# A change to a kernel

A Trainium2 kernel in raw Bass. Each change is traced through the code before it is run; then its result is given, and at the end why.

## The inputs

From the reference program:

~~~python
D_MODEL = 1024
BATCH = 1
SEQ = 512
DEPTH = 2
GRID_W = 64
CTX_LEN = 256
N_MIXERS = 2
N_A_LAYERS = (DEPTH + 1) // 2
N_B_LAYERS = DEPTH // 2
CHUNK = 64
EPS = 1e-6
N_MOD = 6
A_HEADS = 8
A_DK = D_MODEL // 16
A_DV = D_MODEL // 8
A_PROJ = 2 * A_HEADS * A_DK + 2 * A_HEADS * A_DV + 4 * A_HEADS
CONV_W = 5
B_HEADS = 8
B_DK = D_MODEL // B_HEADS
B_DV = D_MODEL // B_HEADS
B_PROJ = 2 * B_HEADS * B_DK + 2 * B_HEADS * B_DV
ROPE_BASE = 10000.0
N_EXPERTS = 16
EXPERT_FF = D_MODEL
CAPACITY_FACTOR = 2
DEPTH_2 = 1
MIX_WIDTH = D_MODEL
DA_HEADS = 4
DA_QK_DIM = 64
DA_V_DIM = 2 * DA_QK_DIM
DA_WIDTH = DA_HEADS * DA_V_DIM
GLA_HEADS = 4
GLA_V_DIM = 64
GLA_K_DIM = GLA_V_DIM // 2
GLA_WIDTH = GLA_HEADS * GLA_V_DIM
GLA_GATE_RANK = 16
GLA_GATE_NORM = 16.0
GLA_CHUNK = 64
POOL_WINDOWS = (2, 4, 8, 16)
POOL_GROUPS = 4
POOL_WIDTH = MIX_WIDTH - DA_WIDTH - GLA_WIDTH
POOL_GROUP_DIM = POOL_WIDTH // POOL_GROUPS
DA_Q_COLS = DA_HEADS * 2 * DA_QK_DIM
DA_V_COLS = DA_WIDTH
def setup_inputs(seed=0):
    out = dict(first_inputs(seed))
    for name, value in second_inputs(seed + 1).items():
        if name != "x":
            out[name + "_2"] = value
    return out
def setup_inputs(seed=0):
    import zlib
    import numpy as np
    out = dict(_drawn_inputs(seed))
    spreads = {}
    factors = {'norm_mix_g': 4.553,
     'norm_ffn_g': 4.888,
     'mlstm_conv_b': 8.0,
     'mlstm_igate_b': 8.0,
     'mlstm_head_norm_g': 5.833,
     'ret_group_norm_g': 8.0,
     'lambda_vecs_2': 5.166,
     'gla_gate_b_2': 5.596}
    for name, (base, spread) in spreads.items():
        noise = np.random.default_rng([zlib.crc32(name.encode()), seed]).standard_normal(out[name].shape)
        drawn = base * np.exp(spread * noise) if base else spread * noise
        out[name] = jnp.asarray(drawn.astype(out[name].dtype))
    for name, factor in factors.items():
        out[name] = (out[name] * factor).astype(out[name].dtype)
    return out
~~~

## The kernel

This version passes the check below. Parts that the changes do not touch are left out, as marked.

~~~python
from contextlib import ExitStack
import numpy as np
import concourse.bass as bass
from concourse import mybir
F32 = mybir.dt.float32
U32 = mybir.dt.uint32
ACT = mybir.ActivationFunctionType
ALU = mybir.AluOpType
AX_X = mybir.AxisListType.X
P = 128
D = 1024
KT = D // P
LAT, CTX = 512, 256
TOK = LAT + CTX
LT, CT = LAT // P, CTX // P
# ... lines 16 to 25 left out
CHUNK_COLS = 256
FFN = 2816
DA_HEADS, DA_QK = 4, 64
GLA_HEADS, GLA_DK, GLA_DV, GLA_RANK, GLA_CHUNK = 4, 32, 64, 16, 64
# ... lines 30 to 68 left out
    def __init__(self, eng, sem, at=0):
        self.eng, self.sem, self.at = eng, sem, at
# ... lines 71 to 74 left out
class Kept:
    def __init__(self, nc, ctx):
        sb = lambda n, s: ctx.enter_context(nc.sbuf_tensor(n, s, F32))
# ... lines 78 to 89 left out
    def col(self, name, n=0):
        return self.vec[:, VEC_AT[name] + n, :]
    def cols(self, name, n):
        at = VEC_AT[name]
        return self.vec[:, at:at + n, 0]
def square_sums(ctx, nc, K, name, parts, ready, sq=None, pairs=False, open_end=False):
    if sq is None:
        sq = ctx.enter_context(nc.sbuf_tensor(f"{name}_sq", [P, 2, TOK], F32))
    def squares(act, sig, c=None):
# ... lines 99 to 119 left out
class Feed:
    SLOTS = 4
    def __init__(self, nc, ctx, name, layers, slots=None):
# ... lines 123 to 128 left out
        if slots is None:
            self.slots = ctx.enter_context(nc.sbuf_tensor(f"{name}_slots", [P, self.SLOTS, words], F32))
        self.sig = Signals(nc, name)
        self.landed = [self.sig[f"landed_{s}"] for s in range(self.SLOTS)]
        self.at = 0
# ... lines 134 to 140 left out
        at = g % self.SLOTS
# ... lines 142 to 147 left out
        at = self.at if layer is None else layer
# ... lines 149 to 155 left out
    def wait(self, eng, c, layer=None):
# ... lines 157 to 164 left out
        sb = lambda n, s: ctx.enter_context(nc.sbuf_tensor(f"{name}_{n}", s, F32))
        pb = lambda n, s: ctx.enter_context(nc.psum_tensor(f"{name}_{n}", s, F32))
        self.K, self.dram, self.sig, self.parts = K, dram, sig, parts
        self.w = sb("ada_w", [P, KT, D])
        self.row = sb("ada_row", [P, D // 4])
        self.ps, self.ps_t = pb("ada_ps", [P, 512]), pb("ada_pst", [P, 512])
    def products(self, pe, n, landed):
        sig = self.sig
# ... lines 173 to 187 left out
        sig, K = self.sig, self.K
        layer, part = self.parts[n]
        dve.wait_ge(sig["ada_turned"], n + 1)
        turned = self.ps_t[:, 0:2 * P].rearrange("p (b c r) -> p c b r", b=2, c=4)
        at = VEC_AT["ada_b"] + layer * 48 + part * KT
# ... lines 193 to 196 left out
        if part in (1, 4):
# ... lines 198 to 205 left out
class SideModulations(Modulations):
    PIECES = 4
    def __init__(self, nc, ctx, K, dram, sig, name, parts, room=None, rooms=None):
        sb = lambda n, s: ctx.enter_context(nc.sbuf_tensor(f"{name}_{n}", s, F32))
        self.K, self.dram, self.sig, self.parts = K, dram, sig, parts
        self.rooms = rooms or [(sb("ada_w", [P, 2, D])[:] if room is None else room).rearrange("p q (c n) -> p q c n", c=4)]
        self.row = sb("ada_row", [P, D // 4])
        self.bank = bank = ctx.enter_context(nc.psum_tensor(f"{name}_ada_ps", [P, 512], F32))
        self.ps, self.ps_t = bank[:, 0:256], bank[:, 256:512]
    def load(self, eng, m):
        r = m % len(self.rooms)
        if m >= len(self.rooms):
            eng.wait_ge(self.sig["ada_piece"], m - len(self.rooms) + 1)
        layer, part = self.parts[m // self.PIECES]
# ... lines 220 to 222 left out
    def piece(self, pe, m):
        sig = self.sig
        n, p = m // self.PIECES, m % self.PIECES
        r = m % len(self.rooms)
        pe.wait_ge(sig[f"ada_landed_{r}"], 16 * (m // len(self.rooms) + 1))
# ... lines 228 to 246 left out
        self.K, self.dram, self.sig, self.rooms = K, dram, Signals(nc, "late"), (sixth, last)
# ... lines 248 to 254 left out
        self.row, self.ps, self.ps_t = row, bank[:, 0:256], bank[:, 256:512]
    def tensor(self, pe):
        sig = self.sig
# ... lines 258 to 272 left out
        K = self.K
# ... lines 274 to 279 left out
def first_stage(nc, K, dram, prefetch):
    sig = Signals(nc, "first")
    with ExitStack() as ctx:
# ... lines 283 to 287 left out
        with nc.Block() as block:
# ... lines 289 to 299 left out
            def _(act):
# ... lines 301 to 312 left out
                act.activation(root, ps_c[:, 0:TT], ACT.Sqrt, bias=K.col("eps"), scale=1.0 / (32 * D)).then_inc(sig["root"], 1)
# ... lines 314 to 341 left out
class Seven:
    FIRST, LATER, SPREAD = (1, 2, 5, 6, 7, 3, 4), (1, 6, 5, 7, 2, 3, 4), (1, 5, 2, 6, 7, 3, 4)
    def __init__(self, nc, ctx, K, dram, name, feed, rhs, sums, evacuate, make=True, by_token=False, mods=(), on_scalar=None,
# ... lines 345 to 348 left out
        self.before = before
# ... lines 350 to 354 left out
        self.nc, self.K, self.feed, self.rhs, self.sums, self.evacuate = nc, K, feed, rhs, sums, evacuate
        self.make, self.by_token, self.mods, self.on_scalar = make, by_token, mods, on_scalar
        self.after, self.beside, self.limit, self.norm, self.awake, self.late = after, beside or {}, limit, norm, awake, late
# ... lines 358 to 364 left out
        self.sig = Signals(nc, name)
# ... lines 366 to 376 left out
        else:
            S = ctx.enter_context(nc.sbuf_tensor(f"{name}_s", [P, 2, 3, self.hk, self.width], F32))
            self.S = [S[:, half] for half in range(2)]
            keep = ctx.enter_context(nc.sbuf_tensor(f"{name}_keep", [P, 4, self.N], F32))[:]
        self.first, self.fifth, self.U, self.V = (keep[:, n] for n in range(4))
        self.ps = ps if ps is not None else ctx.enter_context(nc.psum_tensor(f"{name}_ps", [P, 7, 512], F32))
# ... lines 383 to 439 left out
        sig, feed, beside, limit = self.sig, self.feed, self.beside, self.limit
# ... lines 441 to 461 left out
        sig, apart, K = self.sig, self.apart, self.K
# ... lines 463 to 508 left out
        at = self.order(c).index(p)
        if (c, at) in self.piece_after:
# ... lines 511 to 528 left out
        sig, apart = self.sig, self.apart
# ... lines 530 to 552 left out
        sig, A = self.sig, self.A
# ... lines 554 to 565 left out
        sig, B = self.sig, lambda j, i: self.B(j, i, c)
# ... lines 567 to 575 left out
        sig, B, norm, per = self.sig, self.B, self.norm, self.per
        first, fifth, U, V = self.first, self.fifth, self.U, self.V
        bank, made = self.bank, self.made
# ... lines 579 to 666 left out
    for S in stages:
# ... lines 668 to 695 left out
    def __init__(self, K, segments, gain, shift, given=False, late=None):
        self.K, self.segments, self.gain, self.shift, self.given, self.late = K, segments, gain, shift, given, late
        self.tiles = segments[-1][1] // P
    def begin(self, nc, ctx, sig, name, ps, columns):
        self.sig, self.ps, self.columns = sig, ps, columns
        sb = lambda n, s: ctx.enter_context(nc.sbuf_tensor(f"{name}_{n}", s, F32))
# ... lines 702 to 706 left out
        K, sig = self.K, self.sig
# ... lines 708 to 718 left out
        K, sig = self.K, self.sig
# ... lines 720 to 734 left out
        K, sig, n = self.K, self.sig, self.tiles
# ... lines 736 to 753 left out
class LateDouble:
    items = 3
    def __init__(self, K, rhs, sums, once, scale, mean, s, diag):
        self.K, self.rhs, self.sums, self.once, self.scale = K, rhs, sums, once, scale
        self.mean, self.s, self.diag = mean, s, diag
    def begin(self, nc, ctx, sig, name):
        self.sig = sig
        self.bank = ctx.enter_context(nc.psum_tensor(f"{name}_norm_ps", [P, 512], F32))
# ... lines 762 to 765 left out
    def vector_begin(self, dve, sig=None):
        K, sig = self.K, self.sig
# ... lines 768 to 783 left out
    def tensor(self, pe, c, p):
        sig = self.sig
        for n, at in enumerate(((0, 4), (1, 5))):
            if (c, p) == at:
                pe.wait_ge(sig["late_diag"], n + 1)
                if n:
                    pe.wait_ge(sig["late_scale"], 1)
                pe.matmul(self.bank[:], self.K.ones[:], self.diag[:, n].rearrange("p t i -> p (t i)"), start=True,
                          stop=True).then_inc(sig["late_spread"], 1)
    def scalar_begin(self, act):
        act.wait_ge(self.sig["late_mean"], 1)
        act.activation(self.s, self.mean, ACT.Sqrt, bias=self.K.col("eps"), scale=1.0 / D).then_inc(self.sig["late_root"], 1)
# ... lines 796 to 799 left out
    def scalar(self, act, sig, c):
        if c < 2:
            act.wait_ge(sig["late_spread"], c + 1)
            act.activation((self.scale, self.once)[c], self.bank[:], ACT.Copy).then_inc(sig["late_scale"], 1)
    def vector(self, dve):
        pass
    def gpsimd(self, pool, sig, out):
        K = self.K
        pool.wait_ge(sig["late_scale"], 1)
# ... lines 809 to 815 left out
class LateNorm:
    SUMMED = KT - 2
    def __init__(self, K, gain, scale, root, diag, sq, ready):
        self.K, self.gain, self.scale, self.root, self.diag, self.sq, self.ready = K, gain, scale, root, diag, sq, ready
    def begin(self, nc, ctx, sig, name):
        self.sig = sig
        self.bank = ctx.enter_context(nc.psum_tensor(f"{name}_norm_ps", [P, 512], F32))
# ... lines 823 to 827 left out
        K, sig = self.K, self.sig
# ... lines 829 to 844 left out
        K, sig = self.K, self.sig
# ... lines 846 to 854 left out
        K, sig = self.K, self.sig
# ... lines 856 to 862 left out
    def scalar_scale(self, act):
        act.wait_ge(self.sig["late_spread"], 1)
        act.activation(self.scale, self.bank[:], ACT.Copy).then_inc(self.sig["late_scale"], 1)
class ScaledGate:
    def __init__(self, nc, ff, late, last):
        self.ff, self.late, self.last = ff, late, last
        self.sig = Signals(nc, "gate")
# ... lines 870 to 884 left out
    def gpsimd(self, pool, sig):
        self.late.sums(pool)
        pool.wait_ge(sig["late_scale"], 1)
# ... lines 888 to 903 left out
def modulated_norm(K, layer, part, segments, given=False, late=None):
    return Norm(K, segments, lambda r, k: K.gain[:, layer, part, r, k, :],
                lambda r, k: K.mod[:, layer, r, 3 * part * KT + k, :], given, late)
def sums_beside(ctx, nc, K, name, width, upto=KT):
# ... lines 908 to 935 left out
def route(nc, K, dram, layer, nt, streams, sorting, sorting_landed, ids, shift_rows, xs, xs_made, next_gather,
          prefetch, prefetch_into_h):
    name = f"route{layer}"
    T = nt * P
    sig = Signals(nc, name)
    router = K.router[:, layer]
    with ExitStack() as ctx:
        sb = lambda n, s, t=F32: ctx.enter_context(nc.sbuf_tensor(f"{name}_{n}", s, t))
# ... lines 944 to 955 left out
        at = len(streams) * KT * EXPERTS
# ... lines 957 to 964 left out
        at = (2 * LT + nt - LT) * GROUP
# ... lines 966 to 984 left out
        with nc.Block(no_gpsimd_drain=True) as block:
# ... lines 986 to 992 left out
            def _(pe):
# ... lines 994 to 1016 left out
                def turn_h(u):
                    tt, half = units[u]
# ... lines 1019 to 1062 left out
            def _(act):
# ... lines 1064 to 1071 left out
                for k in range(KT):
                    gain(k)
                    if k == KT // 2 - 1:
                        act.wait_ge(sig["columns"], 1)
                        act.activation(root[:], columns, ACT.Ln, bias=K.col("eps"), scale=1.0 / D).then_inc(sig["log"], 1)
# ... lines 1077 to 1082 left out
                for u, (tt, half) in enumerate(units):
# ... lines 1084 to 1089 left out
                    act.activation(h_tok[:, tt, half * 512:(half + 1) * 512], ps_t[:, u % 4], ACT.Copy,
                                   scale=root[:, tt:tt + 1]).then_inc(sig["h_copied"], 1)
                    if half:
                        act.wait_ge(sig["h_copied"], u + 1)
                        act.dma_start(by_rows("h_rows")[:, tt], h_tok[:, tt]).then_inc(sig["h_stored"], 16)
# ... lines 1095 to 1190 left out
    parts, at = [], 0
# ... lines 1192 to 1195 left out
class Experts:
    BESIDE = (((), (0, 1, 2), (3, 4, 11), (5, 6, 12)), ((0, 1, 2, 3, 4, 5, 6, 7, 8, 9, 14, -1), (10,), (11,), (12,)))
    def __init__(self, nc, K, dram, layer, room, slots, late=0):
        self.layer, self.room, self.SLOTS, self.dram = layer, room, slots, dram
        self.sig = Signals(nc, f"moe{layer}")
# ... lines 1201 to 1223 left out
        at = self.slot(n)
# ... lines 1225 to 1229 left out
        source, at = self.source[n], self.slot(n)
# ... lines 1231 to 1255 left out
    def load_rest(self, sp):
        early = [n % self.AHEAD for part in self.BESIDE[self.layer] for n in part]
# ... lines 1258 to 1263 left out
def experts_stage(nc, K, dram, layer, segments, W, then=None):
    nt = LT if len(segments) == 1 else TT
    both = nt == TT
# ... lines 1267 to 1276 left out
        sb = lambda n, s, t=F32: ctx.enter_context(nc.sbuf_tensor(f"{name}_{n}", s, t))
# ... lines 1278 to 1282 left out
        sig = W.sig
# ... lines 1284 to 1613 left out
                        dve.tensor_tensor(weigh[:, :, 1], K.cols("final_g", KT), K.cols("final_g", KT),
                                          ALU.mult).then_inc(sig["weigh"], 1)
                    if then:
                        dve.tensor_tensor(then.gains[:, :, 0], K.cols("final_g", KT), K.cols("attn_norm_g", KT),
                                          ALU.mult).then_inc(sig["then_gains"], 1)
# ... lines 1619 to 1693 left out
    sb = lambda n, s: ctx.enter_context(nc.sbuf_tensor(f"gates_{n}", s, F32))
# ... lines 1695 to 1698 left out
    ps = ctx.enter_context(nc.psum_tensor("gates_ps", [P, 1024], F32))
# ... lines 1700 to 1798 left out
    sig = Signals(nc, "v")
# ... lines 1800 to 1808 left out
        ps = ctx.enter_context(nc.psum_tensor("v_ps", [P, 3, 512], F32))
# ... lines 1810 to 1911 left out
def add_mask(dve, chunks, h):
# ... lines 1913 to 1917 left out
    ins.then_inc(sig["masked"], 1)
# ... lines 1919 to 1924 left out
def exps(act, chunks, gate_tok, h, d, tiles):
    sig, E = chunks["sig"], chunks["E"]
    act.wait_ge(sig["masked"], h + 1)
# ... lines 1928 to 1938 left out
def mlstm_attention(nc, K, dram, qk, v, o, gate_room, gate_tok, feed, o_slots, chunks):
    sig, E, W, decay = (chunks[n] for n in ("sig", "E", "W", "decay"))
    W1 = DV + 1
    STEPS = TT - 1
    PAIRS = HEADS // 2
    place = [[ORDER[d].index(t) for t in range(TT)] for d in range(2)]
    with ExitStack() as ctx:
# ... lines 1946 to 1949 left out
        state = room[:, TOK:TOK + 4 * STEPS * W1].rearrange("p (a d s c) -> p a d s c", a=2, d=2, s=STEPS)
# ... lines 1951 to 1971 left out
        with nc.Block() as block:
# ... lines 1973 to 1988 left out
            def _(pe):
# ... lines 1990 to 2010 left out
                def update(p, s):
# ... lines 2012 to 2014 left out
                    if n >= 1:
                        pe.wait_ge(sig["state"], n)
# ... lines 2017 to 2038 left out
                def outs(h, q):
# ... lines 2040 to 2049 left out
                    if q == 0:
                        pe.wait_ge(sig["q_scaled"], p + 1)
                        pe.wait_ge(sig["state"], STEPS * (p + 1))
# ... lines 2053 to 2157 left out
            def _(dve):
# ... lines 2159 to 2179 left out
                def grow(p, s):
# ... lines 2181 to 2184 left out
                    if s:
                        dve.wait_ge(sig["state"], n)
# ... lines 2187 to 2195 left out
                    ins.then_inc(sig["state"], 1)
# ... lines 2197 to 2258 left out
MLSTM_ROOMS = (3 * TOK, KT * (TOK + 6), TT * HEADS * (DV + 1), KT * TOK, Feed.SLOTS * KT * CHUNK_COLS)
# ... lines 2260 to 2372 left out
def retention_layer(nc, K, dram, W):
    SCALE = DV ** -0.5
    NT = 5 * P + 4
    with ExitStack() as ctx:
# ... lines 2377 to 2404 left out
        with ExitStack() as sub:
            s = sub.enter_context(nc.sbuf_tensor("rkv_s", [P, 2 * 3 * KT // 2 * CHUNK_COLS], F32))[:]
            keep = sub.enter_context(nc.sbuf_tensor("rkv_keep", [P, 4 * TOK // 2], F32))[:]
            rk = Seven(nc, sub, K, dram, "rk", feed, K.h, halves, add_into(k), rooms=(s[:, s.shape[1] // 2:], keep),
                       norm=modulated_norm(K, 1, 0, BOTH, given=True))
            rv = Seven(nc, sub, K, dram, "rv", feed, K.h, halves, evacuate_v, make=False, by_token=True, after=centre_behind,
                       rooms=(s, keep), prev=rk)
# ... lines 2412 to 2414 left out
        tables, words = K.sumsq[:, 0:NT], K.sumsq[:, NT:NT + 6 * 16]
        later, sooner, once, ahead, behind = (tables[:, n * P:(n + 1) * P] for n in range(5))
# ... lines 2417 to 2419 left out
        rooms = [t[:, :, LAT:TOK].rearrange("p (q c) n -> p q c n", q=2) for t in (K.x, K.h)]
        rsig = Signals(nc, "ret")
        with ExitStack() as sub:
# ... lines 2423 to 2430 left out
            def turn_and_log(dve, sig, c):
# ... lines 2432 to 2436 left out
                if c == 3:
# ... lines 2438 to 2441 left out
                    dve.wait_ge(rsig["tables"], 16)
# ... lines 2443 to 2446 left out
            def load_tables(sp, sig):
                sp.dma_start(tables, dram["ret_tables"]).then_inc(rsig["tables"], 16)
# ... lines 2449 to 2454 left out
            keep = sub.enter_context(nc.sbuf_tensor("rqg_keep", [P, 4 * LAT // 2], F32))[:]
# ... lines 2456 to 2458 left out
            rg = Seven(nc, sub, K, dram, "rg", feed, latents, tails(K), add_into(g), make=False, on_scalar=first, after=turn_q,
                       rooms=(s, keep), prev=rq,
# ... lines 2461 to 2464 left out
        with ExitStack() as sub:
# ... lines 2466 to 2469 left out
            state = feed.slots[:, 3].rearrange("p (b d s c) -> p b d s c", b=2, d=2, s=LT)
# ... lines 2471 to 2483 left out
            with nc.Block() as block:
# ... lines 2485 to 2489 left out
                def _(pe):
# ... lines 2491 to 2508 left out
                    def outer(h):
                        pe.wait_ge(sig["forth_out"], 2 * h + 2)
                        pe.wait_ge(sig["back_out"], 2 * h + 2)
                        if h:
                            pe.wait_ge(sig["grown"], 2 * LT * h)
# ... lines 2514 to 2518 left out
                    def mix(h):
# ... lines 2520 to 2526 left out
                        pe.wait_ge(sig["grown"], 2 * LT * (h + 1))
# ... lines 2528 to 2531 left out
                        mm.then_inc(sig["mixed"], 1)
# ... lines 2533 to 2566 left out
                def _(act):
# ... lines 2568 to 2589 left out
                    def square(h):
                        act.wait_ge(sig["mixed"], h + 1)
# ... lines 2592 to 2594 left out
                    def root(h):
# ... lines 2596 to 2598 left out
                        act.activation(rstd, ps_n[:], ACT.Ln, bias=K.col("eps"), scale=1.0 / DV).then_inc(sig["log"], 1)
# ... lines 2600 to 2625 left out
                def _(dve):
# ... lines 2627 to 2643 left out
                    def weigh(h):
                        dve.wait_ge(sig["scores"], h + 1)
                        if h >= 2:
                            dve.wait_ge(sig["mixed"], h - 1)
# ... lines 2648 to 2650 left out
                    def decay_q(h):
                        dve.wait_ge(sig["q_exp"], h + 1)
                        if h >= 2:
                            dve.wait_ge(sig["mixed"], h - 1)
# ... lines 2655 to 2659 left out
                    def grow(h):
                        dve.wait_ge(sig["outer"], h + 1)
                        if h >= 2:
                            dve.wait_ge(sig["mixed"], h - 1)
                        for s in range(LT):
                            for d in range(2):
# ... lines 2666 to 2668 left out
                                else:
                                    dve.wait_ge(sig["grown"], 2 * (LT * h + s) + d - 1)
# ... lines 2671 to 2673 left out
                                ins.then_inc(sig["grown"], 1)
# ... lines 2675 to 2725 left out
def hybrid_tables(nc, ctx, dram, mixed):
    sb = lambda n, s: ctx.enter_context(nc.sbuf_tensor(f"hyt_{n}", s, F32))
    NB = 5 * P
    T = {"w_lr": sb("w_lr", [P, KT, 32]), "gla_gate_w": sb("gate_w", [P, P]), "keep": sb("keep", [P, LAT]),
         "causal": sb("causal", [P, P]), "heads": sb("heads", [P, GLA_HEADS * GLA_DV]), "reverse": sb("reverse", [P, P]),
         "spread": sb("spread", [P, 4, 32]), "back": sb("back", [P, 3, P]), "rel_bias": sb("rel", [32, DA_HEADS])}
    T["pool_w"] = sb("pool_w", [P, 2, P])
    flat = mixed[:].rearrange("p k t -> p (k t)")
    T["bucket"], T["never"], T["by_dist"] = flat[0:32, 0:NB], flat[0:DA_HEADS, NB:2 * NB], flat[0:DA_HEADS, 2 * NB:3 * NB]
    T["slanted"] = mixed[:, 4:8]
    def load(pool, sig):
        for n in ("w_lr", "bucket", "rel_bias", "never", "gla_gate_w", "spread", "back", "reverse", "keep", "causal", "heads"):
            dst = T[n] if n in ("bucket", "never") else T[n][:]
            pool.dma_start(dst, dram[n]).then_inc(sig["tables"], 16)
# ... lines 2740 to 2747 left out
def hybrid_mixers(nc, K, dram, feed, f, v, mixed, T, sig, rooms):
    H, C, PAD = DA_HEADS, GLA_CHUNK, 16
    N, W, NB = LAT // C, GLA_HEADS * GLA_DV, 5 * P
    units = [(h, i) for h in range(H) for i in (range(LT) if h < H - 1 else reversed(range(LT)))]
    NUM = len(units)
    with ExitStack() as ctx:
        sb = lambda n, s: ctx.enter_context(nc.sbuf_tensor(f"hym_{n}", s, F32))
        s = rooms[0].rearrange("p (n a t) -> p n a t", n=3, a=2)
        bias = rooms[1].rearrange("p (h t) -> p h t", h=H)
        wt = rooms[2].rearrange("p (u t c) -> p u t c", u=2, t=LT)
# ... lines 2758 to 2762 left out
        ua, ub = sb("ua", [P, 2, PAD + LAT]), sb("ub", [P, 2, PAD + LAT])
        ps = ctx.enter_context(nc.psum_tensor("hym_ps", [P, 8, 512], F32))
# ... lines 2765 to 2772 stand in the diff
        gla_sq = (to_end, b)
        qk_sq = lambda u: s[:, u // 2, u % 2] if u < 6 else bias[:, u - 6]
        by_chunk = lambda t: t[:].rearrange("p (n c) -> p n c", c=C)
        group = lambda h: slice(32 * h, 32 * h + 32)
        with nc.Block() as block:
# ... lines 2778 to 2791 left out
            def _(pe):
                def values(t):
                    c, tt = divmod(t, LT)
                    if tt == 0:
# ... lines 2796 to 2804 stand in the diff
                    if h >= 2:
                        pe.wait_ge(sig["k_scaled"], h - 1)
# ... lines 2807 to 2829 left out
                    for j in range(i + 1):
                        mm = pe.transpose(ps[:, 6, j * P:(j + 1) * P], s[:, u % 3, 0, j * P:(j + 1) * P], K.ident[:])
                    mm.then_inc(sig["turned"], 1)
# ... lines 2833 to 2839 stand in the diff
                    for j in range(i + 1):
                        mm = pe.matmul(to, v[:, j, h * P:(h + 1) * P], wt[:, u % 2, j], start=(j == 0), stop=(j == i))
# ... lines 2842 to 2848 stand in the diff
                def linear_scores(h):
                    if h == 1:
                        pe.wait_ge(sig["k_tok"], 1)
                    elif h >= 2:
                        pe.wait_ge(sig["masked"], h - 1)
# ... lines 2854 to 2857 left out
                    mm.then_inc(sig["linear_scores"], 1)
                def outer(n):
                    if n < 2:
# ... lines 2861 to 2871 stand in the diff
                    pe.matmul(ps[:, (t + 1) % 2], T["pool_w"][:, t], ub[:, t, PAD:], start=True,
                              stop=True).then_inc(sig["pool_product"], 1)
                def linear_mix(pair):
# ... lines 2875 to 2877 left out
                    for t in range(LT):
                        for n in (2 * t, 2 * t + 1):
                            pe.matmul(to[:, n * C:(n + 1) * C], state(n)[:, pair * P:(pair + 1) * P],
                                      q_dec[:, n * C:(n + 1) * C], start=(n % 2 == 0), stop=False, skip_group_check=True)
                        for h in (2 * pair, 2 * pair + 1):
                            rows = slice(GLA_DV * (h % 2), GLA_DV * (h % 2 + 1))
                            mm = pe.matmul(to[rows, t * P:(t + 1) * P], v[:, t, H * P + h * GLA_DV:H * P + (h + 1) * GLA_DV],
                                           att[:, h, t * P:(t + 1) * P], start=False, stop=True, skip_group_check=True)
# ... lines 2886 to 2919 left out
                pe.wait_ge(sig["tables"], T["count"])
# ... lines 2921 to 2928 left out
                values(0)
# ... lines 2930 to 2937 left out
                values(1)
                values(2)
# ... lines 2940 to 2947 left out
                values(3)
# ... lines 2949 to 2953 left out
                scores(0)
                pe.wait_ge(sig["bias"], H)
                for u in range(NUM + 2):
# ... lines 2957 to 2963 stand in the diff
                        linear_scores(1)
                    elif u == 6:
                        linear_scores(3)
                    elif u < 10:
                        outer(2 * (u - 7) + 1)
                    elif u == 11:
# ... lines 2970 to 2986 stand in the diff
                    elif u == 11:
                        linear_mix(0)
                    elif u == 14:
# ... lines 2990 to 3000 left out
            @block.scalar
            def _(act):
# ... lines 3003 to 3009 stand in the diff
                    act.activation(bias[:, h], ps[:, 4 + h % 2], ACT.Copy).then_inc(sig["bias"], 1)
                def scale_second(u):
# ... lines 3012 to 3021 left out
                def keep_turned(u):
                    h, i = units[u]
                    act.wait_ge(sig["turned"], u + 1)
                    if u >= 2:
                        act.wait_ge(sig["mixed"], u - 1)
                    act.activation(wt[:, u % 2, 0:i + 1].rearrange("p j c -> p (j c)"), ps[:, 6, 0:(i + 1) * P],
                                   ACT.Copy).then_inc(sig["turned_out"], 1)
                def keep_head(h):
                    act.wait_ge(sig["mixed"], LT * (h + 1))
                    act.activation(mixed[:, h], ps[:, 7], ACT.Copy).then_inc(sig["out"], 1)
                    act.wait_ge(sig["out"], h + 1)
                    act.activation(head_sq(h), halves(mixed[:, h]), ACT.Square).then_inc(sig["head_squared"], 1)
                def keep_last(part):
                    h = H - 1
                    act.wait_ge(sig["mixed"], NUM - 1 + part)
                    a, e = ((P, LAT), (0, P))[part]
                    act.activation(mixed[:, h, a:e], ps[:, (7, 2)[part], a:e], ACT.Copy).then_inc(sig["out"], 1)
                    act.wait_ge(sig["out"], H + part)
                    for c in range(2):
                        a0, e0 = max(a, 256 * c), min(e, 256 * c + 256)
                        if a0 < e0:
                            ins = act.activation(head_sq(h)[:, c, a0 - 256 * c:e0 - 256 * c], mixed[:, h, a0:e0], ACT.Square)
                    ins.then_inc(sig["head_squared"], 1)
                def keep_pool(t):
                    act.wait_ge(sig["pool_product"], t + 1)
                    act.activation(mixed[:, 6 + t], ps[:, (t + 1) % 2], ACT.Copy,
                                   scale=K.col("pool_scale", t)).then_inc(sig["pool_out"], 1)
                def keep_linear(pair):
                    act.wait_ge(sig["linear_mixed"], pair + 1)
                    act.activation(mixed[:, 4 + pair], ps[:, (pair + 1) % 2], ACT.Copy).then_inc(sig["linear_out"], 1)
                    act.wait_ge(sig["linear_out"], pair + 1)
                    act.activation(gla_sq[pair][:], mixed[:, 4 + pair], ACT.Square).then_inc(sig["linear_squared"], 1)
# ... lines 3054 to 3057 left out
                keep_v(0)
                act.wait_ge(sig["qk_summed"], 1)
                act.activation(root[:], ps[:, 6], ACT.Ln, bias=K.col("eps")).then_inc(sig["qk_log"], 1)
                act.wait_ge(sig["qk_log"], 1)
                act.activation(root[:], root[:], ACT.Exp, scale=-0.5).then_inc(sig["qk_root"], 1)
                keep_v(1)
# ... lines 3064 to 3069 left out
                keep_v(2)
                keep_bias(0)
                keep_bias(1)
                keep_v(3)
                keep_bias(2)
                keep_bias(3)
                for u in range(NUM):
# ... lines 3077 to 3087 stand in the diff
                        act.activation(k_inv[:], b[:], ACT.Exp, scale=-1.0)
                        act.activation(k_end[:], to_end[:], ACT.Exp)
                        act.activation(decay[:], by_chunk(b)[:, :, C - 1], ACT.Exp).then_inc(sig["linear_exp"], 1)
# ... lines 3091 to 3102 left out
                    if u == 14:
                        act.wait_ge(sig["first_summed"], 1)
                        act.activation(root[0:96], ps[0:96, 1], ACT.Ln, bias=K.col("eps")[0:96]).then_inc(sig["first_log"], 1)
# ... lines 3106 to 3111 left out
                for part, (a, e) in enumerate(((P, LAT), (0, P))):
                    act.wait_ge(sig["last_summed"], part + 1)
                    act.activation(last_root[group(H - 1), a:e], ps[group(H - 1), (3, 5)[part], a:e], ACT.Ln,
                                   bias=K.col("eps")[group(H - 1)]).then_inc(sig["last_log"], 1)
# ... lines 3116 to 3119 left out
            def _(dve):
# ... lines 3121 to 3135 left out
                def mask(h):
                    dve.wait_ge(sig["linear_scores"], h + 1)
                    dve.tensor_tensor(att[:, h].rearrange("p (t c) -> p t c", c=P),
                                      ps[:, (h + 1) % 2].rearrange("p (t c) -> p t c", c=P),
                                      T["causal"][:].unsqueeze(1).to_broadcast([P, LT, P]), ALU.mult).then_inc(sig["masked"], 1)
                def grow(n):
                    dve.wait_ge(sig["outer"], n + 1)
                    dve.tensor_tensor(grown[:, n % 2], ps[:, (n + 1) % 2, 0:W], T["heads"][:], ALU.mult).then_inc(sig["grown"], 1)
                    if n + 1 < N:
                        dve.wait_ge(sig["grown"], n + 1)
                        step(dve.scalar_tensor_tensor(state(n + 1), state(n), decay[:, n:n + 1], grown[:, n % 2],
                                                      ALU.mult, ALU.add))
                def scale_first(n):
# ... lines 3149 to 3151 left out
                    else:
                        m = n - H + 1
                        ins = dve.tensor_tensor(mixed[:, 4 + m], mixed[:, 4 + m], ps[:, n % 2], ALU.mult)
# ... lines 3155 to 3167 left out
                dve.tensor_tensor(gain[:], K.col("q_norm_g"), K.col("k_norm_g"), ALU.mult).then_inc(sig["gain"], 1)
                dve.tensor_scalar(K.col("subln_g"), K.col("subln_g"), 1.0 - LAM_INIT, None, ALU.mult).then_inc(sig["gain"], 1)
# ... lines 3170 to 3175 left out
                step(dve.tensor_scalar(z[:], ps[:, 7], K.col("gate_b"), None, ALU.add))
# ... lines 3177 to 3189 left out
                for u, (h, i) in enumerate(units):
# ... lines 3191 to 3207 left out
                    elif u == 1:
                        decays()
                    elif u == 3:
                        decayed()
# ... lines 3212 to 3218 stand in the diff
                    elif u == 6:
                        mask(3)
                        grow(0)
                    elif 7 <= u < 10:
                        grow(2 * (u - 7) + 1)
                    elif u == 10:
                        dve.sem_inc(sig["states"], 1)
                    elif u == 13:
                        dve.wait_ge(sig["linear_squared"], 2)
                        dve.wait_ge(sig["silu"], 1)
                        for m in range(2):
                            dve.scalar_tensor_tensor(mixed[:, 4 + m], mixed[:, 4 + m], K.col("gla_norm_g"), f[:, 10 + m],
# ... lines 3231 to 3238 left out
                for part, (a, e) in enumerate(((P, LAT), (0, P))):
                    dve.wait_ge(sig["last_spread"], part + 1)
                    dve.scalar_tensor_tensor(mixed[:, H - 1, a:e], mixed[:, H - 1, a:e], K.col("subln_g"),
# ... lines 3242 to 3266 left out
class HybridStart:
    FF, SUMS, ROWS, SLOTS, REST = (0, 11264), (11264, 15360), (16384, 20480), (20480, 28672), (28672, 30720)
    def __init__(self, nc, ctx, K, dram, room):
        self.room = room
        part = lambda at: room[:, at[0]:at[1]]
        self.ff = part(self.FF).rearrange("p (k t) -> p k t", t=LAT)
# ... lines 3273 to 3278 stand in the diff
def hybrid_block(nc, K, dram, out, then):
    def add(dve, step, n, a, b, psum, extra):
# ... lines 3281 to 3286 left out
    HF = FT // 2
    with ExitStack() as ctx:
# ... lines 3289 to 3305 stand in the diff
                def tables_and_scales(pool, hin_sig):
                    tables["load"](pool, sig)
# ... lines 3308 to 3314 stand in the diff
        slots.append(ctx.enter_context(nc.sbuf_tensor("feed_f_slot", [P, words], F32))[:])
        feed_f = Feed(nc, ctx, "feed_f", [(dram["ffn_gate"], KT, CHUNK_COLS), (dram["ffn_up"], KT, CHUNK_COLS),
                                          (dram["ffn_down"], FT, P)], slots)
        sums = 3 * HF * P
        s = ctx.enter_context(nc.sbuf_tensor("ff_s", [P, sums], F32))[:]
        keep = ctx.enter_context(nc.sbuf_tensor("ff_keep", [P, 4 * LAT // 2], F32))[:]
# ... lines 3321 to 3324 left out
        product = ctx.enter_context(nc.sbuf_tensor("ff_product", [P, 4, LAT // 2], F32))
        gate_scale = ctx.enter_context(nc.sbuf_tensor("ff_scale", [P, LAT], F32))[:]
        root = ctx.enter_context(nc.sbuf_tensor("ff_root", [P, LT], F32))[:]
        def last_of_x(act, k):
            act.wait_ge(hout.sig["c12" if k % 2 == 0 else "c21"], k // 2 + 1)
        late = LateNorm(K, lambda k: K.col("ffn_norm_g", k), gate_scale, root, product[:, 2:4].rearrange("p n t -> p (n t)"),
# ... lines 3331 to 3366 left out
        hout = Seven(nc, ctx, K, dram, "hout", feed, mixed, tails(K), add, rooms=(small, keep),
                     beside={"scalar": squares_and_gains, "gpsimd": add_squares})
        ffg = Seven(nc, ctx, K, dram, "ffg", feed_f, latents, tails(K), add_into(ff), make="begun", on_scalar=first, late=late,
                    beside={"scalar": gate.scalar, "gpsimd": gate.gpsimd}, rooms=(small, keep), prev=hout, order=Seven.SPREAD)
        ffu = Seven(nc, ctx, K, dram, "ffu", feed_f, latents, tails(K), multiply, make=False, after=begin_down,
                    beside={"scalar": gate.last_scalar, "gpsimd": gate.last_gpsimd}, rooms=(small, keep), prev=ffg, turn=1)
# ... lines 3373 to 3378 left out
def program(nc, dram, out):
    with ExitStack() as ctx:
        K = Kept(nc, ctx)
        with nc.sbuf_tensor("room0", [P, sum(MLSTM_ROOMS)], F32) as room:
# ... lines 3383 to 3385 left out
        with ExitStack() as late:
            room = late.enter_context(nc.sbuf_tensor("room1", [P, sum(RETENTION_ROOMS) + 2 * D], F32))
            W = Experts(nc, K, dram, 1, room[:], 18, late=2)
            then = HybridStart(nc, late, K, dram, room[:])
# ... lines 3390 to 3453 left out
def chunked(w, cols=CHUNK_COLS):
    k, n = w.shape
    return w.reshape(k // P, P, n // cols, cols).transpose(2, 1, 0, 3)
def lay_out(i):
    i = {k: np.asarray(v) for k, v in i.items()}
    a = {}
    x = np.concatenate([i["x"][0], i["ctx"][0]], 0)
    a["x"] = x.T.reshape(KT, P, TOK).transpose(1, 0, 2)
    two = lambda v: np.concatenate([v.reshape(64, 1)] * 2, 0)
# ... lines 3463 to 3468 left out
    vectors = {
        "c": by_channel(i["c"]), "c_ctx": by_channel(i["c_ctx"]), "ada_b": by_channel(i["ada_b"]),
        "norm_mix_g": by_channel(i["norm_mix_g"]), "norm_ffn_g": by_channel(i["norm_ffn_g"]),
        "final_g": by_channel(i["final_norm_g"]), "conv_w": by_channel(i["mlstm_conv_w"]),
# ... lines 3473 to 3483 left out
    a["vec"] = np.concatenate([vectors[n] for n, _ in VECTORS], 1)
    for layer in range(DEPTH):
# ... lines 3486 to 3491 left out
        if layer == 1:
            last = w[EXPERTS * 3 - 1].reshape(2, 4, P, 2, D // 2).transpose(3, 0, 2, 1, 4).reshape(4, P, 2, D)
            experts = np.concatenate([experts[:-4], last], 0)
# ... lines 3495 to 3498 left out
    a["mlstm_qk"], a["mlstm_v"], a["mlstm_o"] = (chunked(w[:, n * D:(n + 1) * D]) for n in range(3))
    a["gate_w"] = w[:, 3 * D:].reshape(KT, P, 4 * HEADS).transpose(1, 0, 2)
    a["mlstm_w_out"] = chunked(i["mlstm_w_out"][0])
    w = i["ret_w_in"][0]
    a["ret_q"], a["ret_k"], a["ret_v"], a["ret_g"] = (chunked(w[:, n * D:(n + 1) * D]) for n in range(4))
# ... lines 3504 to 3510 stand in the diff
    a["gla_gate_w"][:, 0:GLA_RANK] = i["gla_gate_w_2"][0]
    a["gla_gate_w"] = a["gla_gate_w"].reshape(P, P)
    a["rel_bias"] = i["rel_bias_2"]
    a["pool_w"] = i["pool_w_2"][0]
    a["hy_w_out"] = chunked(i["w_out_2"][0])
    a["ffn_gate"], a["ffn_up"] = chunked(i["w_gate_2"][0]), chunked(i["w_up_2"][0])
    a["ffn_down"] = chunked(i["w_down_2"][0], P)
# ... lines 3518 to 3536 left out
~~~

## The check

Each version is built for the chip and then run in the instruction-level simulator with its race detector on. The run must end, and the outputs must be finite and agree with the reference within bounds. A version can fail by a data race, a semaphore race, a deadlock, NaN or inf, wrong values, a read of memory that it has not written, or a refusal by the build. The simulator fills memory that was never written with NaN and refuses most reads of bytes that still belong to an earlier tile.

## Change 1, to the kernel above

~~~diff
--- before.py
+++ after.py
@@ -2765,8 +2765,10 @@
         q_dec, k_inv, k_end = ya, yc, yd
         k_tok, grown = z[:].rearrange("p (t c) -> p t c", c=P), low[:].rearrange("p (r w) -> p r w", w=W)
         last_root = z
-        att = K.h[:, 0:GLA_HEADS, 0:LAT]
-        state = lambda n: K.h[:, 4 + n // 2, (n % 2) * W:(n % 2 + 1) * W]
+        att = sb("att", [P, GLA_HEADS, LAT])
+        state = lambda n: rooms[3][:, n * W:(n + 1) * W]
+        LATE_VALUES = {7: 8, 8: 9, 9: 10, 10: 11}
+        values_at = lambda t: ps[:, t % 2 if t < 2 * LT else 1, 0:CHUNK_COLS]
         share = K.h[:, 0:4, LAT:TOK]
         halves = lambda t: t.rearrange("p (a n) -> p a n", a=2)
         head_sq = lambda h: K.x[:, 2 * h:2 * h + 2, LAT:TOK]
@@ -2796,9 +2798,11 @@
                         feed.wait(pe, c)
                     if t >= 2:
                         pe.wait_ge(sig["v"], t - 1)
+                    if t >= 2 * LT:
+                        pe.wait_ge(sig["grown"], 2 * (t - 2 * LT) + 1)
                     ring = feed.slot(c)
                     for k in range(KT):
-                        mm = pe.matmul(ps[:, t % 2, 0:CHUNK_COLS], K.h[:, k, tt * P:(tt + 1) * P], ring[:, k],
+                        mm = pe.matmul(values_at(t), K.h[:, k, tt * P:(tt + 1) * P], ring[:, k],
                                        start=(k == 0), stop=(k == KT - 1))
                     mm.then_inc(sig["hv"], 1)
                 def spread_k(h):
@@ -2833,7 +2837,7 @@
                 def mix(u):
                     h, i = units[u]
                     pe.wait_ge(sig["turned_out"], u + 1)
-                    pe.wait_ge(sig["v"], LT * (h // 2 + 1))
+                    pe.wait_ge(sig["v"], LT if h < 2 else 2 * LT + i + 1 if h == 2 else 3 * LT)
                     if u % LT == 0 and h >= 1:
                         pe.wait_ge(sig["out"], h)
                     to = ps[:, 7, i * P:(i + 1) * P] if u < NUM - 1 else ps[:, 2, 0:P]
@@ -2842,7 +2846,7 @@
                     mm.then_inc(sig["mixed"], 1)
                 def turn_k():
                     pe.wait_ge(sig["decayed"], 1)
-                    pe.wait_ge(sig["v"], 3 * LT)
+                    pe.wait_ge(sig["v"], 2 * LT)
                     for t in range(LT):
                         mm = pe.transpose(ps[:, 0, t * P:(t + 1) * P], k_end[:, t * P:(t + 1) * P], K.ident[:])
                     mm.then_inc(sig["k_turned"], 1)
@@ -2861,11 +2865,14 @@
                         pe.wait_ge(sig["masked"], 3 + n)
                     else:
                         pe.wait_ge(sig["grown"], n - 1)
+                    if n % 2 == 0 and n >= 2:
+                        pe.wait_ge(sig["v"], 2 * LT + n // 2)
                     rows = slice(C * (n % 2), C * (n % 2 + 1))
                     pe.matmul(ps[:, (n + 1) % 2, 0:W], k_tok[rows, n // 2], v[rows, n // 2, H * P:H * P + W],
                               start=True, stop=True).then_inc(sig["outer"], 1)
                 def pool_product(t):
                     if t == 0:
+                        pe.wait_ge(sig["v"], 3 * LT)
                         pe.wait_ge(sig["pool_w"], 64)
                         pe.wait_ge(sig["pooled"], 1)
                     pe.wait_ge(sig["grown"], N - 1 - t)
@@ -2957,7 +2964,7 @@
                     if u + 1 < NUM:
                         scores(u + 1)
                     if u < 4:
-                        values(4 + 2 * u)
+                        values(4 + u)
                     elif u == 4:
                         turn_k()
                     elif u == 5:
@@ -2970,17 +2977,17 @@
                         pool_product(1)
                     elif u == 12:
                         linear_mix(1)
+                    if u in LATE_VALUES:
+                        values(LATE_VALUES[u])
                     if u >= 2:
                         mix(u - 2)
                     if 1 <= u <= NUM:
                         turn(u - 1)
-                    if u < 4:
-                        values(5 + 2 * u)
-                    elif u == 4:
+                    if u == 4:
                         linear_scores(0)
                     elif u == 5:
                         linear_scores(2)
-                    elif u < 10:
+                    elif 6 <= u < 10:
                         outer(2 * (u - 6))
                     elif u == 10:
                         pool_product(0)
@@ -3003,7 +3010,8 @@
                 def keep_v(t):
                     c, tt = divmod(t, LT)
                     act.wait_ge(sig["hv"], t + 1)
-                    act.activation(v[:, tt, c * CHUNK_COLS:(c + 1) * CHUNK_COLS], ps[:, t % 2, 0:CHUNK_COLS],
+                    at = (0, 2, 1)[c] * CHUNK_COLS
+                    act.activation(v[:, tt, at:at + CHUNK_COLS], values_at(t),
                                    ACT.Copy).then_inc(sig["v"], 1)
                 def keep_bias(h):
                     act.wait_ge(sig["reversed"], h + 1)
@@ -3077,11 +3085,12 @@
                     if u >= 1:
                         scale_second(u - 1)
                     exponentials(u)
+                    if u in LATE_VALUES:
+                        keep_v(LATE_VALUES[u])
                     if u >= 1:
                         keep_turned(u - 1)
                     if u < 4:
-                        keep_v(4 + 2 * u)
-                        keep_v(5 + 2 * u)
+                        keep_v(4 + u)
                     if u == 2:
                         act.wait_ge(sig["decays"], 1)
                         act.activation(q_dec[:], b[:], ACT.Exp)
@@ -3212,7 +3221,6 @@
                     elif u == 4:
                         mask(0)
                     elif u == 5:
-                        dve.wait_ge(sig["v"], 3 * LT - 2)
                         step(dve.memset(state(0), 0.0))
                         mask(1)
                         mask(2)
@@ -3273,6 +3281,7 @@
         self.sums = four_sums((part(self.SUMS), 4, LAT // 2))
         self.rows = part(self.ROWS).rearrange("p (k t) -> p k t", t=LAT)
         self.mixers = room[:, self.SUMS[0]:self.ROWS[1]]
+        self.rest = part(self.REST)
         self.gains = ctx.enter_context(nc.sbuf_tensor("hy_gains", [P, KT, 1], F32))
         self.feed = Feed(nc, ctx, "feed_h", [(dram[n], KT, CHUNK_COLS) for n in ("hy_in", "hy_v", "hy_w_out")],
                          part(self.SLOTS).rearrange("p (s n) -> p s n", s=Feed.SLOTS))
@@ -3289,17 +3298,17 @@
         feed, ff = then.feed, then.ff
         f, mixed = ff[:, 0:14], ff[:, 14:14 + KT]
         with ExitStack() as early:
-            once = early.enter_context(nc.sbuf_tensor("hy_once", [P, LAT], F32))
             rooms = words_of(then.mixers, LT * 768, 3 * 2 * LAT, DA_HEADS * LAT, 2 * LT * P)
             v = rooms[0].rearrange("p (t n) -> p t n", t=LT)
             sig = Signals(nc, "hym")
             tables = hybrid_tables(nc, early, dram, mixed)
             FINISH = ((), (0,), (1, 2), (3,), (4, 5), (6,), (7,))
-            def finish_x(dve, sig, c):
-                for k in FINISH[c]:
-                    dve.wait_ge(sig["late_scale"], 2)
-                    dve.scalar_tensor_tensor(K.x[:, k, 0:LAT], K.x[:, k, 0:LAT], K.col("final_g", k), once[:], ALU.mult, ALU.mult)
             with ExitStack() as sub:
+                once = sub.enter_context(nc.sbuf_tensor("hin_once", [P, LAT], F32))
+                def finish_x(dve, sig, c):
+                    for k in FINISH[c]:
+                        dve.wait_ge(sig["late_scale"], 2)
+                        dve.scalar_tensor_tensor(K.x[:, k, 0:LAT], K.x[:, k, 0:LAT], K.col("final_g", k), once[:], ALU.mult, ALU.mult)
                 small = lambda n, shape: sub.enter_context(nc.sbuf_tensor(f"hin_{n}", shape, F32))[:]
                 late = LateDouble(K, then.rows, then.sums, once[:], small("scale", [P, LAT]), small("mean", [P, LT]),
                                   small("root", [P, LT]), small("diag", [P, 2, LT, P]))
@@ -3308,7 +3317,7 @@
                     late.gpsimd(pool, hin_sig, f)
                 seven(nc, K, dram, "hin", feed, latents, tails(K), add_into(f), after=finish_x, late=late, before=late,
                       beside={"gpsimd": tables_and_scales, "scalar": late.scalar})
-            hybrid_mixers(nc, K, dram, feed, f, v, mixed, tables, sig, rooms[1:])
+            hybrid_mixers(nc, K, dram, feed, f, v, mixed, tables, sig, rooms[1:] + [then.rest])
             sig.release()
         words = FT * P
         slots = [then.mixers[:, n * words:(n + 1) * words] for n in range(3)]
@@ -3504,7 +3513,7 @@
     a["ret_w_out"] = chunked(i["ret_w_out"][0])
     w = i["w_in_2"][0]
     a["hy_in"] = chunked(np.concatenate([w[:, 0:1024], w[:, 1536:1792], w[:, 2064:2576]], 1))
-    a["hy_v"] = chunked(np.concatenate([w[:, 1024:1536], w[:, 1792:2048]], 1))
+    a["hy_v"] = chunked(np.concatenate([w[:, 1024:1280], w[:, 1792:2048], w[:, 1280:1536]], 1))
     a["w_lr"] = np.zeros((P, KT, 32), np.float32)
     a["w_lr"][:, :, 0:GLA_RANK] = w[:, 2048:2064].reshape(KT, P, GLA_RANK).transpose(1, 0, 2)
     a["gla_gate_w"] = np.zeros((4, 32, P), np.float32)
~~~

### Trace

1. The diff, hunk by hunk.
- 2765: `att` leaves `K.h` for a new [P,4,512] tensor. `state(n)` leaves `K.h` for `rooms[3]`. `LATE_VALUES` and `values_at` are new.
- 2796: `values(t)` waits on `grown` for t≥8 and writes `values_at(t)`.
- 2833: `mix` gets new `v` counts. 2842: `turn_k` waits for v≥8 instead of 12.
- 2861: even `outer(n≥2)` waits on `v`. `pool_product(0)` waits for v≥12.
- 2957/2970: values 4..7 are issued at u=0..3 and values 8..11 at u=7..10. The second chain is guarded by `6 <= u < 10`.
- 3003/3077: `keep_v` has a column permutation (0,2,1) and new places in the loop.
- 3212: DVE drops its wait on v≥10.
- 3273/3289/3308: `self.rest` is added, `once` moves into `sub`, and the fourth room is passed.
- 3504: the columns of `hy_v` are reordered.

2. Do columns and weights agree? Chunk 0 is w[1024:1280] (heads 0,1) and goes to v column 0. Chunk 1 is w[1792:2048] (the linear heads) and goes to 2*256=512=`H*P`. Chunk 2 is w[1280:1536] (heads 2,3) and goes to 256. `outer` and `linear_mix` read from 512, while `mix(h=2)` reads from 256. The permutation and the layout match.

3. Are all values made once? Before the loop come t=0..3, then `values(4 + u)` gives 4..7 and `LATE_VALUES` gives 8..11. ACT keeps 0..3, 4..7 and 8..11 in the same order, so `v` equals t+1 after `keep_v(t)`.

4. Early banks. `values(4)` (bank 0) waits v≥3, so `keep_v(2)` has read bank 0. `values(7)` (bank 1) waits v≥6, covering `keep_v(5)`. `turn_k` writes bank 0 with v≥8, so both banks have been read. `linear_scores(0)` on bank 1 follows on the same queue. v≥8 also covers the linear columns that `outer` reads.

5. Late values all use bank 1, which even outers also use ((n+1)%2=1).
- u=6 end: `outer(0)` writes bank 1, and `grow(0)` reads it and sets grown=1.
- u=7: `outer(1)` writes bank 0. `values(8)` waits grown≥1 and writes bank 1. `outer(2)` at the end waits v≥8+1=9, so `keep_v(8)` has read.
- u=8: `values(9)` waits grown≥3, after `grow(2)`. `outer(4)` waits v≥10.
- u=9: `values(10)` waits grown≥5, and `outer(6)` waits v≥11.
- u=10: `values(11)` waits grown≥7, and `pool_product(0)` on bank 1 waits v≥12.

`grown` is incremented by the instruction that reads PSUM, so its value means the read is complete. No pair of PE write, ACT read and DVE read on bank 1 overlaps. Bank 0 keeps the old chain of odd outers.

6. Can these waits close a cycle? At u=7, PE waits grown≥1. DVE reaches `grow(0)` in its iteration 6 after `mask(3)`, whose scores PE issued at u=6. ACT `keep_v(8)` stands after `exponentials(7)`, whose scores PE issued at u=6, and before `keep_turned(6)`, which needs PE's `turn(6)` later in u=7. PE's `mix(5)` needs turned_out≥6 from ACT iteration 6. Nothing circular appears. At u=10, `values(11)` needs `grow(6)`, hence `outer(6)` (end of u=9), hence v≥11 from ACT iteration 9. `keep_v(11)` follows `exponentials(10)`, fed by `scores(10)` issued at PE u=9. This also closes.

The site of the even `grow` calls is left out. The chain puts `states` at u=10, which already needs them finished, and the old even outers and `pool_product(0)` waited for the same grown counts later in the same PE iteration. The only PE work between the new and old wait points is the products of `values(t)`, `mix(u-2)` and `turn(u-1)`. No printed DVE line before a grow waits on those.

7. `mix` waits. For h=0,1 v≥4 covers chunk 0. For h=2, i=0 reads tile 0 of chunk 2, `keep_v(8)`, so v≥9; i=3 needs v≥12. The formula 8+i+1 gives these. `mix(8)` runs at PE u=10, while ACT issues `keep_v(8)` at u=7. For h=3 the order is reversed, and v≥12 covers every tile.

8. `K.h` stays readable until u=10. Its two former writers in latent columns, `att` and `state`, are gone. `share` is `K.h[:, 0:4, LAT:TOK]`, outside the columns tt*P up to 512 that `values` reads. Unprinted lines could write there, but no printed one does.

9. The removed DVE wait. v≥10 gave at least ten completed products before `memset(state(0))` wrote into `K.h[:, 4]`. The memset now writes `rooms[3]`, which `values` does not read. `mask(1)` and `mask(2)` write the separate `att`, and their PSUM inputs are ordered by `linear_scores`. Nothing printed still depends on that wait.

10. `rooms[3]`. The call passes `rooms[1:]`, three entries, plus `then.rest`, so index 3 is `rest`. REST is 30720-28672=2048 words; states 0..7 take 8*256=2048. It starts where SLOTS ends, so feed DMAs stay clear, and it lies beyond `mixers` (up to 20480) and FF (up to 11264). State(0) is memset before `grow(0)`, and state(n+1) is written before use. `att[:, h]` is fully written by `mask(h)` before `linear_mix` at u=11/12: `outer(1)` on PE already waits masked≥4.

11. Feed ring. Chunk 2 is held until u=10. The loader is left out. `hv` still rises in t order, so a wait of LT*(c+1) would still mean that chunk c has been consumed; only its timing shifts.

12. `once`. `finish_x` and `LateDouble` use it only inside `sub`, and the mixers call receives no `once`. The later lines left out come after `early` has closed.

13. Space. `att` adds 4*512*4=8192 bytes to the mixers' phase, and `once` takes 2048 off, so it grows by 6144. The total cannot be formed, since `Kept`, the full room size and lines 2758-2762 are missing. The hin phase shares the tables and also holds, if it allocates its own room, S of 2*3*4*128 words (12 KiB), a keep of about 4 KiB, and once, scale and diag (8 KiB): about 24 KiB. The mixers hold `ua`/`ub` at 8.25 KiB, `att` at 8 KiB, and named one-row buffers such as ya, yc, yd, z, b, low, to_end and root at about 2 KiB each if [P,512]: near 32 KiB. That is an estimate, but it suggests the mixers are the larger of the two; whether they become the new peak stays open.

14. Operand legality. `state(n)` is a two-dimensional fp32 SBUF slice used as stationary operand and as DVE input and output. `att` is fp32 in SBUF. ACT reads 256 columns of one PSUM bank. All are legal, and each product stays inside its 2 KiB bank.

15. Weighing. The riskiest new access is `values(8..11)` sharing bank 1 with the even outers. It is closed by `pe.wait_ge(sig["grown"], 2 * (t - 2 * LT) + 1)` on one side and `pe.wait_ge(sig["v"], 2 * LT + n // 2)` plus v≥12 in `pool_product` on the other. What remains is SBUF space and unseen uses of REST or `K.h`. The forecast is that the version passes.

Verdict before the run: it passes the check (chance of passing: 84 in 100).

### Result

The version passed the check. It also gave the right result on a Trainium2 chip.

## Why change 1 passed

A near version failed with a data race:

~~~text
PsumBankConflict: PSUM bank conflict (core 0): Activation READ(hym_ps) and the earlier PE WRITE(hym_ps) both use PSUM bank 1, partitions 0-31, and nothing orders them: the earlier instruction is PE instruction #11046 and engine Activation is only synchronized with PE instructions through #11045.
Prior Instruction I-18931 :  PE Matmult wait:S[hym_masked]>=3 out=[dt.float32@hym_ps_set+512:[[4096, 128], [1, 256]]] in=[dt.float32@room1_set+11776:[[30720, 64], [1, 256]], dt.float32@hym_z_set:[[512, 64], [1, 128]]] start_tensor_calc=True stop_tensor_calc=True tile_size=(64, 128) tile_position=(0, 0)  update:S[hym_outer]++1
[cut]
~~~

From that version to this one (the hunks that bear on the fault; 2 others are left out):

~~~diff
--- before.py
+++ after.py
@@ -2768,6 +2768,6 @@
         att = sb("att", [P, GLA_HEADS, LAT])
         state = lambda n: rooms[3][:, n * W:(n + 1) * W]
-        LATE_VALUES = {6: 8, 7: 9, 8: 10, 9: 11}
-        values_at = lambda t: ps[:, t % 2, 0:CHUNK_COLS] if t < 2 * LT else ps[:, (t + 1) % 2, CHUNK_COLS:2 * CHUNK_COLS]
+        LATE_VALUES = {7: 8, 8: 9, 9: 10, 10: 11}
+        values_at = lambda t: ps[:, t % 2 if t < 2 * LT else 1, 0:CHUNK_COLS]
         share = K.h[:, 0:4, LAT:TOK]
         halves = lambda t: t.rearrange("p (a n) -> p a n", a=2)
@@ -2799,8 +2799,6 @@
                     if t >= 2:
                         pe.wait_ge(sig["v"], t - 1)
-                    if t == 2 * LT:
-                        pe.wait_ge(sig["masked"], 3)
-                    if t == 2 * LT + 1:
-                        pe.wait_ge(sig["masked"], 4)
+                    if t >= 2 * LT:
+                        pe.wait_ge(sig["grown"], 2 * (t - 2 * LT) + 1)
                     ring = feed.slot(c)
                     for k in range(KT):
@@ -2868,4 +2866,6 @@
                     else:
                         pe.wait_ge(sig["grown"], n - 1)
+                    if n % 2 == 0 and n >= 2:
+                        pe.wait_ge(sig["v"], 2 * LT + n // 2)
                     rows = slice(C * (n % 2), C * (n % 2 + 1))
                     pe.matmul(ps[:, (n + 1) % 2, 0:W], k_tok[rows, n // 2], v[rows, n // 2, H * P:H * P + W],
@@ -2978,10 +2978,10 @@
                     elif u == 12:
                         linear_mix(1)
+                    if u in LATE_VALUES:
+                        values(LATE_VALUES[u])
                     if u >= 2:
                         mix(u - 2)
                     if 1 <= u <= NUM:
                         turn(u - 1)
-                    if u in LATE_VALUES:
-                        values(LATE_VALUES[u])
                     if u == 4:
                         linear_scores(0)
~~~

In `LATE_VALUES` trips 7 to 10, three engines share PSUM bank 1. PE writes `values(8)` to `values(11)` and the even outers there, Activation reads in `keep_v`, and Vector reads in `grow`.

Two waits keep them in turn. `values(8)` waits `grown`≥1, after `grow(0)` has read. `outer(2)` waits `v`≥9, after `keep_v(8)` has read. The pattern repeats with `grown` 3, 5, 7 and `v` 10, 11, and `pool_product(0)` closes it at `v`≥12.

The near version issued `values(8)` at u=6 into bank 1, columns 256 to 511, just before `outer(0)` into columns 0 to 255. `outer(0)` waited only on `masked`≥3. Nothing made it wait for `keep_v(8)`. The message names that matmul, `wait:S[hym_masked]>=3` with `update:S[hym_outer]++1`, PE #11046. Activation was synchronized only through #11045. The reader is likely `keep_v(8)`, as the message prints only `Activation READ(hym_ps)`.

The deciding rule is from the message and the PSUM page of the Trainium skill: two engines must be ordered by bank and quadrant, so disjoint columns do not help. Here `values(8)` comes one trip later, behind `grow(0)`, and `pe.wait_ge(sig["v"], 2 * LT + n // 2)` guards each later even outer.

The trace in hindsight. Step 5 decided it: it walks bank 1 through u=6 to u=10 with both waits at their values, up to `grown`≥7 and `v`≥12. Step 6 leaned on the unseen place of the even `grow` calls, step 8 on unprinted writers of `K.h`, step 11 on the left-out loader, and step 13 on estimated room sizes (near 32 KiB against about 24 KiB). The clean run settles that the build had space, no cycle arose, and the checker saw no conflict in these places; the chip run gave right values.

To carry over. When a product is moved into a PSUM bank that another chain already uses, check that each later write to that bank waits for the other engine's last read of it, even where the columns are disjoint.
